# Layer B: new order of the dilated-attention units, a new home for the layer-1 memory keys and values, and the sample streams' operands

A Trainium2 kernel in Tile, reviewed for correctness before it was run.

## The reference

~~~python
import jax
import jax.numpy as jnp
from jax import lax
import numpy as np
D_MODEL = 1024
BATCH = 1
SEQ = 1024
DEPTH = 2
DEC_BATCH = 8
DEC_SEQ = 8
PAST_LEN = 1024
PAGE_SIZE = 128
N_A_LAYERS = DEPTH // 2
N_B_LAYERS = DEPTH - N_A_LAYERS
MIX_WIDTH = D_MODEL
MEM_HEADS = 4
MEM_HEAD_DIM = 64
MEM_WIDTH = MEM_HEADS * MEM_HEAD_DIM
N_MEM = 256
MAIN_WIDTH = MIX_WIDTH - MEM_WIDTH
RET_HEADS = 6
RET_HEAD_DIM = MAIN_WIDTH // RET_HEADS
RET_CHUNK = 128
DIL_PAIRS = ((128, 1), (512, 4), (2048, 16))
GROUP_HEADS = 4
DIL_HEADS = GROUP_HEADS * len(DIL_PAIRS)
DIL_HEAD_DIM = MAIN_WIDTH // DIL_HEADS
FFN_HIDDEN = -((-8 * D_MODEL) // (3 * 256)) * 256
ROPE_THETA = 10000.0
LN_EPS = 1e-5
ALPHA = (2 * DEPTH) ** 0.25
BETA = (8 * DEPTH) ** -0.25
kernel_name = 'yoco_retention_dilated_attn_step'
def layer_norm(x, g, b):
    xf = x.astype(jnp.float32)
    mu = jnp.mean(xf, -1, keepdims=True)
    var = jnp.mean(jnp.square(xf - mu), -1, keepdims=True)
    y = (xf - mu) * lax.rsqrt(var + LN_EPS) * g.astype(jnp.float32) + b.astype(jnp.float32)
    return y.astype(x.dtype)
def deepnorm_residual(x, h, g, b):
    return layer_norm(ALPHA * x + h, g, b)
def swiglu_ffn(x, w_in, w_out):
    gate, up = jnp.split(x @ w_in, 2, axis=-1)
    return (jax.nn.silu(gate) * up) @ w_out
def rope(x, pos):
    d = x.shape[-1]
    inv = ROPE_THETA ** (-jnp.arange(0, d, 2, dtype=jnp.float32) / d)
    ang = pos[:, None] * inv[None, :]
    cos = jnp.cos(ang)[:, None, :]
    sin = jnp.sin(ang)[:, None, :]
    xf = x.astype(jnp.float32)
    x1, x2 = xf[..., : d // 2], xf[..., d // 2:]
    return jnp.concatenate([x1 * cos - x2 * sin, x2 * cos + x1 * sin], -1).astype(x.dtype)
def project_memory_kv(mem, w):
    b, n, _ = mem.shape
    return (mem @ w).reshape(b, n, 2, MEM_HEADS, MEM_HEAD_DIM)
def memory_attention(q, mem_kv):
    b, s = q.shape[0], q.shape[1]
    sc = jnp.einsum('bshd,bnhd->bhsn', q, mem_kv[:, :, 0]).astype(jnp.float32) * MEM_HEAD_DIM ** -0.5
    p = jax.nn.softmax(sc, axis=-1).astype(q.dtype)
    o = jnp.einsum('bhsn,bnhd->bshd', p, mem_kv[:, :, 1])
    return o.reshape(b, s, MEM_WIDTH)
def retention_log_decay():
    return jnp.log1p(-jnp.exp2(-5.0 - jnp.arange(RET_HEADS, dtype=jnp.float32)))
def retention_inputs(x, w_in, pos):
    b, s, _ = x.shape
    q, k, v, gate, qm = jnp.split(x @ w_in, [MAIN_WIDTH, 2 * MAIN_WIDTH, 3 * MAIN_WIDTH, 4 * MAIN_WIDTH], axis=-1)
    heads = lambda t: t.reshape(b, s, RET_HEADS, RET_HEAD_DIM)
    q = rope(heads(q), pos)
    k = rope(heads(k), pos) * RET_HEAD_DIM ** -0.5
    tr = lambda t: t.astype(jnp.float32).transpose(0, 2, 1, 3)
    return tr(q), tr(k), tr(heads(v)), gate, qm.reshape(b, s, MEM_HEADS, MEM_HEAD_DIM)
def retention_chunk(q, k, v, state, log_g):
    c = q.shape[2]
    i = jnp.arange(c, dtype=jnp.float32)
    diff = i[:, None] - i[None, :]
    lg = log_g[:, None, None]
    decay = jnp.where(diff >= 0, jnp.exp(jnp.maximum(diff, 0.0) * lg), 0.0)
    inner = jnp.einsum('bhqk,bhkv->bhqv', jnp.einsum('bhqd,bhkd->bhqk', q, k) * decay, v)
    cross = jnp.einsum('bhqd,bhdv->bhqv', q, state) * jnp.exp((i[None, :, None] + 1.0) * lg)
    k_dec = k * jnp.exp((c - 1.0 - i)[None, :, None] * lg)
    new_state = jnp.exp(c * lg) * state + jnp.einsum('bhkd,bhkv->bhdv', k_dec, v)
    return inner + cross, new_state
def retention_prompt(q, k, v, log_g):
    b, h, s, dk = q.shape
    dv = v.shape[-1]
    nc = s // RET_CHUNK
    blocks = lambda t: t.reshape(b, h, nc, RET_CHUNK, t.shape[-1]).transpose(2, 0, 1, 3, 4)
    def step(state, qkv):
        qc, kc, vc = qkv
        o, state = retention_chunk(qc, kc, vc, state, log_g)
        return state, o
    state0 = jnp.zeros((b, h, dk, dv), jnp.float32)
    state, o = lax.scan(step, state0, (blocks(q), blocks(k), blocks(v)))
    return o.transpose(1, 2, 0, 3, 4).reshape(b, h, s, dv), state
def retention_output(o, gate):
    b, h, s, dv = o.shape
    mu = jnp.mean(o, -1, keepdims=True)
    var = jnp.mean(jnp.square(o - mu), -1, keepdims=True)
    on = ((o - mu) * lax.rsqrt(var + LN_EPS)).transpose(0, 2, 1, 3).reshape(b, s, h * dv)
    return jax.nn.silu(gate) * on.astype(gate.dtype)
def dilated_inputs(x, w_in, pos):
    b, s, _ = x.shape
    q, qm = jnp.split(x @ w_in, [MAIN_WIDTH], axis=-1)
    q = rope(q.reshape(b, s, DIL_HEADS, DIL_HEAD_DIM), pos)
    return q, qm.reshape(b, s, MEM_HEADS, MEM_HEAD_DIM)
def shared_kv(x, w_kv, pos):
    b, s, _ = x.shape
    kv = (x @ w_kv).reshape(b, s, 2, DIL_HEADS, DIL_HEAD_DIM)
    return jnp.stack([rope(kv[:, :, 0], pos), kv[:, :, 1]], axis=2)
def dilated_prompt(q, k, v, window, dil):
    b, s, hg, d = q.shape
    blk = window // dil
    m = s // dil
    nb = -(-m // blk)
    mp = nb * blk
    def to_blocks(t):
        t = t.reshape(b, m, dil, hg, d).transpose(0, 2, 1, 3, 4)
        t = jnp.pad(t, ((0, 0), (0, 0), (0, mp - m), (0, 0), (0, 0)))
        return t.reshape(b, dil, nb, blk, hg, d)
    def with_prev(t):
        prev = jnp.concatenate([jnp.zeros_like(t[:, :, :1]), t[:, :, :-1]], axis=2)
        return jnp.concatenate([prev, t], axis=3)
    qb = to_blocks(q)
    kk = with_prev(to_blocks(k))
    vv = with_prev(to_blocks(v))
    sc = jnp.einsum('brcqhd,brckhd->brchqk', qb, kk).astype(jnp.float32) * d ** -0.5
    qi = jnp.arange(blk)[:, None]
    kj = jnp.arange(2 * blk)[None, :]
    delta = qi + blk - kj
    band = (delta >= 0) & (delta <= blk)
    valid = band[None] & ((jnp.arange(nb)[:, None, None] > 0) | (kj >= blk)[None])
    sc = jnp.where(valid[:, None], sc, -jnp.inf)
    lse = jax.nn.logsumexp(sc, axis=-1)
    p = jnp.exp(sc - lse[..., None]).astype(v.dtype)
    o = jnp.einsum('brchqk,brckhd->brcqhd', p, vv)
    def from_blocks(t):
        t = t.reshape((b, dil, mp) + t.shape[4:])[:, :, :m]
        t = jnp.swapaxes(t, 1, 2)
        return t.reshape((b, s) + t.shape[3:])
    return from_blocks(o), from_blocks(lse.transpose(0, 1, 2, 4, 3))
def dilated_sample(q, kv_all, window, dil, n_buf):
    t = q.shape[1]
    d = q.shape[-1]
    n = window // dil + 1
    idx = n_buf + jnp.arange(t)[:, None] - dil * jnp.arange(n)[None, :]
    valid = idx >= 0
    kg = kv_all[:, jnp.maximum(idx, 0)]
    sc = jnp.einsum('bthd,btjhd->bhtj', q, kg[:, :, :, 0]).astype(jnp.float32) * d ** -0.5
    sc = jnp.where(valid[None, None], sc, -jnp.inf)
    lse = jax.nn.logsumexp(sc, axis=-1)
    p = jnp.exp(sc - lse[..., None]).astype(q.dtype)
    o = jnp.einsum('bhtj,btjhd->bthd', p, kg[:, :, :, 1])
    return o, lse.transpose(0, 2, 1)
def combine_groups(outs, lses):
    o = jnp.stack(outs, axis=2)
    w = jax.nn.softmax(jnp.stack(lses, axis=2), axis=2)
    o = o * w[..., None].astype(o.dtype)
    return o.reshape(o.shape[0], o.shape[1], -1)
def setup_inputs(seed: int = 0) -> dict:
    key = jax.random.key(seed)
    ks = jax.random.split(key, 20)
    nrm = lambda k, shape, scale=1.0: scale * jax.random.normal(k, shape, jnp.float32)
    d = D_MODEL
    return {
        'x_prompt': nrm(ks[0], (BATCH, SEQ, d)),
        'x_sample': nrm(ks[1], (DEC_BATCH, DEC_SEQ, d)),
        'mem_prompt': nrm(ks[2], (BATCH, N_MEM, d)),
        'cache_mem_kv': nrm(ks[3], (DEPTH, DEC_BATCH, N_MEM, 2, MEM_HEADS, MEM_HEAD_DIM)),
        'state_ret': nrm(ks[4], (N_A_LAYERS, DEC_BATCH, RET_HEADS, RET_HEAD_DIM, RET_HEAD_DIM)),
        'cache_win_kv_g1': nrm(ks[5], (DEC_BATCH, min(DIL_PAIRS[0][0], PAST_LEN), 2, GROUP_HEADS, DIL_HEAD_DIM)),
        'cache_win_kv_g2': nrm(ks[6], (DEC_BATCH, min(DIL_PAIRS[1][0], PAST_LEN), 2, GROUP_HEADS, DIL_HEAD_DIM)),
        'cache_win_kv_g3': nrm(ks[7], (DEC_BATCH, min(DIL_PAIRS[2][0], PAST_LEN), 2, GROUP_HEADS, DIL_HEAD_DIM)),
        'w_in_a': nrm(ks[8], (N_A_LAYERS, d, 4 * MAIN_WIDTH + MEM_WIDTH), d ** -0.5),
        'w_in_b': nrm(ks[9], (N_B_LAYERS, d, MAIN_WIDTH + MEM_WIDTH), d ** -0.5),
        'w_out': nrm(ks[10], (DEPTH, MIX_WIDTH, d), BETA * MIX_WIDTH ** -0.5),
        'w_kv_shared': nrm(ks[11], (d, 2 * MAIN_WIDTH), d ** -0.5),
        'w_mem_kv': nrm(ks[12], (DEPTH, d, 2 * MEM_WIDTH), d ** -0.5),
        'ln_mix_g': 1.0 + nrm(ks[13], (DEPTH, d), 0.02),
        'ln_mix_b': nrm(ks[14], (DEPTH, d), 0.02),
        'ln_ffn_g': 1.0 + nrm(ks[15], (DEPTH, d), 0.02),
        'ln_ffn_b': nrm(ks[16], (DEPTH, d), 0.02),
        'w_ffn_in': nrm(ks[17], (DEPTH, d, 2 * FFN_HIDDEN), d ** -0.5),
        'w_ffn_out': nrm(ks[18], (DEPTH, FFN_HIDDEN, d), BETA * FFN_HIDDEN ** -0.5),
    }
def reference(x_prompt, x_sample, mem_prompt, cache_mem_kv, state_ret, cache_win_kv_g1,
              cache_win_kv_g2, cache_win_kv_g3, w_in_a, w_in_b, w_out, w_kv_shared, w_mem_kv,
              ln_mix_g, ln_mix_b, ln_ffn_g, ln_ffn_b, w_ffn_in, w_ffn_out):
    s = x_prompt.shape[1]
    t = x_sample.shape[1]
    pos_p = jnp.arange(s, dtype=jnp.float32)
    pos_s = PAST_LEN + jnp.arange(t, dtype=jnp.float32)
    log_g = retention_log_decay()
    win_caches = (cache_win_kv_g1, cache_win_kv_g2, cache_win_kv_g3)
    xp, xs = x_prompt, x_sample
    ret_p, ret_s, mem_kv_p = [], [], []
    for l in range(DEPTH):
        mkv_p = project_memory_kv(mem_prompt, w_mem_kv[l])
        mkv_s = cache_mem_kv[l]
        mem_kv_p.append(mkv_p)
        if l < N_A_LAYERS:
            q, k, v, gate, qm = retention_inputs(xp, w_in_a[l], pos_p)
            o, st = retention_prompt(q, k, v, log_g)
            mix_p = jnp.concatenate([retention_output(o, gate), memory_attention(qm, mkv_p)], -1)
            ret_p.append(st.astype(xp.dtype))
            q, k, v, gate, qm = retention_inputs(xs, w_in_a[l], pos_s)
            o, st = retention_chunk(q, k, v, state_ret[l].astype(jnp.float32), log_g)
            mix_s = jnp.concatenate([retention_output(o, gate), memory_attention(qm, mkv_s)], -1)
            ret_s.append(st.astype(state_ret.dtype))
        else:
            if l == N_A_LAYERS:
                kv_p = shared_kv(xp, w_kv_shared, pos_p)
                kv_s = shared_kv(xs, w_kv_shared, pos_s)
                win_p, win_s, kv_all_s = [], [], []
                for g, (window, _) in enumerate(DIL_PAIRS):
                    hs = slice(g * GROUP_HEADS, (g + 1) * GROUP_HEADS)
                    win_p.append(kv_p[:, s - min(window, s):, :, hs])
                    kva = jnp.concatenate([win_caches[g], kv_s[:, :, :, hs]], axis=1)
                    kv_all_s.append(kva)
                    win_s.append(kva[:, kva.shape[1] - min(window, kva.shape[1]):])
            bl = l - N_A_LAYERS
            q_p, qm_p = dilated_inputs(xp, w_in_b[bl], pos_p)
            q_s, qm_s = dilated_inputs(xs, w_in_b[bl], pos_s)
            outs_p, lses_p, outs_s, lses_s = [], [], [], []
            for g, (window, dil) in enumerate(DIL_PAIRS):
                hs = slice(g * GROUP_HEADS, (g + 1) * GROUP_HEADS)
                o, lse = dilated_prompt(q_p[:, :, hs], kv_p[:, :, 0, hs], kv_p[:, :, 1, hs], window, dil)
                outs_p.append(o)
                lses_p.append(lse)
                o, lse = dilated_sample(q_s[:, :, hs], kv_all_s[g], window, dil, win_caches[g].shape[1])
                outs_s.append(o)
                lses_s.append(lse)
            mix_p = jnp.concatenate([combine_groups(outs_p, lses_p), memory_attention(qm_p, mkv_p)], -1)
            mix_s = jnp.concatenate([combine_groups(outs_s, lses_s), memory_attention(qm_s, mkv_s)], -1)
        xp = deepnorm_residual(xp, mix_p @ w_out[l], ln_mix_g[l], ln_mix_b[l])
        xs = deepnorm_residual(xs, mix_s @ w_out[l], ln_mix_g[l], ln_mix_b[l])
        xp = deepnorm_residual(xp, swiglu_ffn(xp, w_ffn_in[l], w_ffn_out[l]), ln_ffn_g[l], ln_ffn_b[l])
        xs = deepnorm_residual(xs, swiglu_ffn(xs, w_ffn_in[l], w_ffn_out[l]), ln_ffn_g[l], ln_ffn_b[l])
    return (xp, xs, jnp.stack(ret_p), jnp.stack(ret_s), jnp.stack(mem_kv_p),
            win_p[0], win_p[1], win_p[2], win_s[0], win_s[1], win_s[2])
_drawn_inputs = setup_inputs
def setup_inputs(seed=0):
    import zlib
    import numpy as np
    out = dict(_drawn_inputs(seed))
    spreads = {}
    factors = {}
    for name, (base, spread) in spreads.items():
        noise = np.random.default_rng([zlib.crc32(name.encode()), seed]).standard_normal(out[name].shape)
        drawn = base * np.exp(spread * noise) if base else spread * noise
        out[name] = jnp.asarray(drawn.astype(out[name].dtype))
    for name, factor in factors.items():
        out[name] = (out[name] * factor).astype(out[name].dtype)
    return out
~~~

## The kernel before

This version passed the check below.

Parts that the change does not touch are left out, as marked.

~~~python
from collections import deque
from contextlib import ExitStack
import concourse.bass as bass
import concourse.tile as tile
from concourse import mybir
from concourse._compat import with_exitstack
F32 = mybir.dt.float32
F32R = mybir.dt.float32r
AF = mybir.ActivationFunctionType
ALU = mybir.AluOpType
AX = mybir.AxisListType
P = 128
D = 1024
KT = 8
NT = 1088
NP = 1024
CH = ((0, 512), (512, 256), (768, 320))
CT = (range(0, 4), range(4, 6), range(6, 9))
chunk_of = lambda T: 0 if T < 4 else 1 if T < 6 else 2
HID = 2816
NF = HID // P
GROUPS = ((0, 4), (4, 8), (8, 12), (12, 16), (16, 19), (19, 22))
ALPHA = 4.0 ** 0.25
EPS = 1e-5
NRH = 6
class Streams:
    def __init__(self, window):
        self.at = (3,)
        self.q, self.t, self.rate, self.credit, self.window = deque(), 0, 1.0, 0.0, window
    def add(self, gen, front=False, level=0):
        item = [gen, self.t, level]
        (self.q.appendleft if front else self.q.append)(item)
    def _advance(self, n, level=2):
        done, moved, seen = 0, True, set()
        while done < n and moved:
            moved, active = False, 0
            for item in list(self.q):
                if item[2] > level:
                    continue
                if callable(item[1]):
# ... lines 41 to 44 left out
                if active > self.window:
                    break
                if id(item) in seen or item[1] > self.t:
                    continue
                seen.add(id(item))
# ... lines 50 to 59 left out
    def tick(self):
        self.t += 1
        self.credit = min(self.credit + self.rate, 2 * self.rate + 1)
        if self.credit >= 1:
            self.credit -= self._advance(int(self.credit))
    def until(self, cond, level=2):
        while not cond():
            assert self.q
            self.t += 1
            for up in range(level, 3):
                if self._advance(self.window, up) or not all(item[2] > up or callable(item[1]) for item in self.q):
                    break
@with_exitstack
def trunk(ctx: ExitStack, tc: tile.TileContext, A: dict, O: dict, g128, g8):
    nc = tc.nc
    pool = lambda name, bufs, **kw: ctx.enter_context(tc.tile_pool(name=name, bufs=bufs, **kw))
# ... lines 76 to 86 left out
    S = Streams(3)
    LNY = ((1, 5, 2), (3, 11, 5), (4, 7, 2))
    LAZY = (14, 14)
    RT = (2.3, 3.0, 1.0, 4.25, 4.25, 2.5)
    LAST = (((1,), (2,)), ((2,), (1,)))
    TK = ((3,), (2, 5), (1, 3, 5), (4,))
    BG = (120, 126, 128)
    PA = (6, 4)
    WIN_ = (5, 4)
    SR = (2, 1)
    SY = (2, 3)
    RY = (2, 2, 5)
    done = set()
    def wait(*keys):
        if not all(k in done for k in keys):
            yield lambda: all(k in done for k in keys)
    def locked(gen):
        while "bank" in done:
            yield lambda: "bank" not in done
        done.add("bank")
        yield from gen
        done.discard("bank")
    def slot(shape, dt=F32, name="slot"):
        return slots.tile(shape, dt, tag="slot", name=name)
    def rt(shape, name="rt"):
        return tp.tile(shape, F32, tag="rt", name=name)
    def bank(name="bank"):
        return pa.tile([P, 512], F32, tag="pa", name=name)
    def dbank(name="pd"):
        return pd.tile([P, 512], F32, tag="pd", name=name)
    def small(n, name):
        return sm.tile([P, n], F32, tag=f"sm{n}", name=name, bufs=12 if n <= 8 else 4)
# ... lines 119 to 122 left out
    def tt(out, a, b, op, eng=None):
        (eng or nc.vector).tensor_tensor(out=out, in0=a, in1=b, op=op)
    kmain = cp.tile([P, 276], F32, name="kmain")
    dma(kmain, A["k_main"])
# ... lines 127 to 129 left out
    kdecs = kmain[:, 262:268]
    bm = kmain[:, 268:276]
    xh = cp.tile([P, KT, NT], F32R, name="xh")
    xl = cp.tile([P, KT, NT], F32R, name="xl")
    mx = cp.tile([P, KT, NT], F32, name="mx")
    xhf = xh.bitcast(F32)
    xlf = xl.bitcast(F32)
    qz = cp.tile([P, 576], F32, name="qz")
    nc.gpsimd.memset(qz, 0.0)
    lnp = cp.tile([P, 64], F32, name="lnp")
    negh = cp.tile([P, 8], F32, name="negh")
    nc.gpsimd.memset(negh, -0.5)
    LATE = 4
    WI, WB, WKV = A["w_in_a"][0], A["w_in_b"][0], A["w_kv_shared"]
    SFD = (0, 1, 2, 4, 6)
    UNITS = ((2, 0), (1, 0), (0, 0), (2, 1), (1, 1), (0, 1))
    plan = []
    def unit_off(gi, j):
        return gi * 256 + j * P
    def add_plan(key, *src, kt=KT, m=P):
        plan.append((key, src, kt, m))
    for l in range(2):
        for u in range(4):
            add_plan(("mkv", l, u), A["w_mem_kv"][l, :, u * P:(u + 1) * P])
    for l in range(2):
        if l == 0:
            for j in range(2):
                add_plan(("qm", 0, j), WI[:, 3072 + j * P:3072 + (j + 1) * P])
            for h in range(NRH):
                for nm, col in (("V", 1536), ("K", 768), ("Q", 0), ("G", 2304)):
                    if nm != "G" or h < LATE:
                        add_plan((nm, h), WI[:, col + h * P:col + (h + 1) * P])
            for h in range(LATE, NRH):
                add_plan(("G", h), WI[:, 2304 + h * P:2304 + (h + 1) * P])
        else:
            for j in range(2):
                add_plan(("qm", 1, j), WB[:, 768 + j * P:768 + (j + 1) * P])
            for gi, j in UNITS:
                off = unit_off(gi, j)
                add_plan(("Vb", gi, j), WKV[:, 768 + off:768 + off + P])
# ... lines 170 to 174 left out
        for blk in range(2):
            for gi, (f0, f1) in enumerate(GROUPS):
                for f in range(f0, f1):
                    add_plan(("sf", l, blk, f), *(A["w_ffn_in"][l, :, o + f * P:o + (f + 1) * P] for o in (0, HID)))
                for c in range(2 if blk == 1 and f1 == NF else 1):
                    for m in range(0, KT, 2):
                        add_plan(("fo", l, blk, gi, c, m), A["w_ffn_out"][l, f0 * P:f1 * P, m * P:(m + 2) * P], kt=f1 - f0, m=2 * P)
    raws, ready_pieces = {}, deque()
    at = {"next": 0, "raw": 0, "entry": 0, "piece": 0}
    def load_raw(i):
        key, srcs, kt, m = plan[i]
        raws[i] = []
        for q, src in enumerate(srcs):
            own = q or (key[0] == "fo" and key[-1] % 4 == 2)
            t = slot([P, KT * P], F32, "rawu") if own else wraw.tile([P, KT * P], F32, tag="raw", name="raw")
            at["dma"] = dma(t[:, :kt * m].rearrange("p (k m) -> p k m", k=kt), src.rearrange("(k p) m -> p k m", p=P)).ins
            raws[i].append(t)
    def halves(src, kt, eng):
        wh = wsp.tile([P, 4, P], F32R, tag="wh", name="wh")[:, :kt]
        wl = wsp.tile([P, 4, P], F32R, tag="wl", name="wl")[:, :kt]
# ... lines 195 to 200 left out
    def emit_piece():
# ... lines 202 to 207 left out
        if key[0] == "sf":
            k4 = lambda t: t.rearrange("p (k m) -> p k m", m=P)
            g1, g2, u1, u2 = (k4(t[:, o:o + 512]) for t in r[:2] for o in (0, 512))
            eng = nc.vector if j in SFD else nc.gpsimd
# ... lines 212 to 244 left out
    def prefetch(n):
        while len(ready_pieces) < n and at["entry"] < len(plan):
            emit_piece()
    def piece(ahead):
# ... lines 249 to 252 left out
    held = []
    def weights(key, ahead=None, keep=False):
        assert plan[at["next"]][0] == key, (plan[at["next"]][0], key)
        at["next"] += 1
# ... lines 257 to 262 left out
    def dense(out, w, rhs, kt=KT):
        for k in range(kt):
            rh, rl = rhs(k)
            wh, wl = (t[:, k % 4, :] for t in w[k // 4])
            mm(out, lhsT=wl, rhs=rh, start=(k == 0), stop=False)
            mm(out, lhsT=wh, rhs=rl, start=False, stop=False)
            mm(out, lhsT=wh, rhs=rh, start=False, stop=(k == kt - 1))
            if k in S.at and kt == KT:
                S.tick()
    def dense_x(w, c):
        c0, n = CH[c]
        ps = dbank()
        dense(ps[:, :n], w, lambda k: (xh[:, k, c0:c0 + n], xl[:, k, c0:c0 + n]))
        return ps[:, :n]
    def v_tiles(V, src, tiles):
# ... lines 278 to 280 left out
            nc.tensor.transpose(b[:a.shape[1], i * P:(i + 1) * P], a, ident)
        full = [T for T in tiles if T < 8]
        n = len(full)
        if n:
            acopy(V[:, full[0]:full[0] + n, :], b[:, :n * P].rearrange("p (i d) -> p i d", i=n))
        if n < len(tiles):
            nc.vector.tensor_copy(V[:64, 8, :], b[:64, n * P:(n + 1) * P])
    def v_chunk(V, w, c):
        c0, n = CH[c]
        ps = dense_x(w, c)
        vT = rt([P, 512], "vT")[:, :n]
        acopy(vT, ps)
        S.tick()
        v_tiles(V, lambda T: vT[:, T * P - c0:min(T * P - c0 + P, n)], CT[c])
    mkv_scr = dr.tile([P, 1536], F32, name="mkv_scr")
    MB = ((4, 5), (3, 1))
    def mkv_view(l):
        return mx[:, MB[l][0], 0:1024].rearrange("p (t c) -> p t c", t=2)
    def mkt_view(l):
        return mx[:, MB[l][1], 0:512].rearrange("p (j n) -> p j n", j=2)
    def mem_load():
        sts = []
        for t in range(2):
            st = slot([P, D], F32, "mst")
            dma(st, A["mem_prompt"][0, t * P:(t + 1) * P, :])
            sts.append(st)
        return sts
    def mem_front(sts):
        mh = [slot([P, 4, 256], F32R, "mh") for _ in range(2)]
        ml = [slot([P, 4, 256], F32R, "ml") for _ in range(2)]
        for t in range(2):
# ... lines 312 to 319 left out
    def mem_kv(l, mh, ml, kt, dst):
        vT = slot([P, 2, 256], F32, "mvT")
        acc = [bank("mkvt") for _ in range(2)]
        for u in range(4):
            w = weights(("mkv", l, u))
            ps = dbank()
            dense(ps[:, :256], w, lambda k: (mh[k // 4][:, k % 4, :], ml[k // 4][:, k % 4, :]))
            t = kt[:, u, :] if u < 2 else vT[:, u - 2, :]
            acopy(t, ps[:, :256])
# ... lines 329 to 380 left out
    def mem_prompt(l, T, kv, kt):
        yield from wait(("qm", l, chunk_of(T)))
        ts_ = slice(T * P, (T + 1) * P)
        for j in range(2):
            ssum = small(2, "mss")
            sb = [bank("S"), bank("S")]
            for h in range(2):
                hs = slice(h * 64, (h + 1) * 64)
                mm(sb[h][:, :256], lhsT=mx[hs, 6 + j, ts_], rhs=kt[hs, j, :], start=True, stop=True)
            nm = small(2, "mnm")
            Pt = rt([P, 2, 256], "mp")
            for h in range(2):
                nc.vector.tensor_reduce(out=nm[:, h:h + 1], in_=sb[h][:, :256], op=ALU.max, axis=AX.X, negate=True)
                nc.scalar.activation(Pt[:, h, :], sb[h][:, :256], AF.Exp, bias=nm[:, h:h + 1],
                                     accum_out=ssum[:, h:h + 1])
            rs = small(2, "mrs")
# ... lines 397 to 406 left out
            yield 1
            ob = bank("mo")
            for t in range(2):
                for h in range(2):
                    v0 = 256 + (2 * j + h) * 64
                    mm(ob[h * 64:(h + 1) * 64, :P], lhsT=kv[:, t, v0:v0 + 64], rhs=pT[:, (2 * h + t) * P:(2 * h + t + 1) * P],
                       start=(t == 0), stop=(t == 1))
            acopy(mx[:, 6 + j, ts_], ob[:, :P])
            yield 1
        done.add(("memT", l, T))
    def mem_sample(l):
        yield from wait(("qm", l, 2))
        work = mx[:, MB[l][1], 512:1024]
        qbd = work.rearrange("p (j b x) -> p j b x", j=2, b=8)
        nc.gpsimd.memset(work, 0.0)
        for j in range(2):
            for h in range(2):
                hs = slice(h * 64, (h + 1) * 64)
                x0 = (2 * j + h) * 8
                nc.vector.tensor_copy(qbd[hs, j, :, x0:x0 + 8], mx[hs, 6 + j, NP:NT].rearrange("p (b t) -> p b t", b=8))
        cache = A["cache_mem_kv"][l].rearrange("b (t p) a h d -> b p t a (h d)", p=P)
        def load(b, a):
# ... lines 429 to 435 left out
        sb = pa.tile([P, 512], F32, tag="pst", name="mstb", bufs=1)
        nxt = [load(0, 0), load(1, 0)]
        for b in range(0, 8, 2):
# ... lines 439 to 448 left out
            for j in range(2):
                for i in range(2):
                    rows, cols = place(b + i)
                    mm(sb[rows, cols], lhsT=qbd[:, j, b + i], rhs=kTs[i][:, j * 256:(j + 1) * 256], start=(j == 0), stop=(j == 1))
        s3 = sb.rearrange("p (f n) -> p f n", f=2)
        nm = small(2, "snm")
        nc.vector.tensor_reduce(out=nm, in_=s3, op=ALU.max, axis=AX.X, negate=True)
# ... lines 456 to 471 left out
        ob = pa.tile([P, 512], F32, tag="pst", name="mso", bufs=1)
# ... lines 473 to 572 left out
    BLK = (((0, 512),), ((512, 256), (768, 320)))
    BCH = ((0,), (1, 2))
# ... lines 575 to 609 left out
    HALF = ((0, 256), (512, 288))
# ... lines 611 to 614 left out
    def combine_x(l, blk):
        yield from wait(*[("ln", 0, l, c) for c in BCH[blk]], ("gates", l, 0) if blk else ("moved", l, 1))
        c0, n = HALF[blk]
        XH, XL = x_sums(blk)
# ... lines 619 to 646 left out
    def new_bank(i):
        if sets["use"]:
            return bank("gb")
        return dbank() if i % 4 < 3 else pa.tile([P, 512], F32, tag="pst", name="gp", bufs=1)
    def ffn(l, background):
        def gates(blk, f, last):
            n = HALF[blk][1]
            XH, XL = x_sums(blk)
# ... lines 655 to 665 left out
            A_, B_, C_, D_ = (new_bank(i)[:, :n] for i in range(4))
# ... lines 667 to 753 left out
    def y_out(c, grow, brow):
        if c == 0:
            yield from wait(("y", 0, 1))
            yield LAZY[1]
        tiles = [(T, P if T < 8 else 64) for T in CT[c]]
        for some in ([[t] for t in tiles] if c == 0 else [tiles]):
            yield from y_tiles(c, some, grow, brow)
    def y_tiles(c, tiles, grow, brow):
        end = (c,) == LAST[1][1]
        st, st6, src = {}, {}, {}
        for half in range(2):
            yield from wait(("y", c, half))
            hs = slice(half * 512, half * 512 + 512)
            for T, n in tiles:
# ... lines 768 to 802 left out
    def layer_a():
# ... lines 804 to 825 left out
        for h in range(NRH):
            if h == LATE:
                S.until(lambda: all(("memT", 0, T) in done for T in range(8)) and ("mems", 0) in done)
            V = slot([P, 9, P], F32, "V")
# ... lines 830 to 854 left out
    def retention(h, qT, kT, V, dmat, dq):
        DT = dmat[:, h * P:(h + 1) * P]
        DTs = dmat[:64, 768 + h * 64:768 + (h + 1) * 64]
        prev = None
        for c in range(3):
            yield from wait(("Q", h, c))
            yield RY[0] if h < RY[2] else 1
            c0, n = CH[c]
# ... lines 863 to 917 left out
            if samp:
                o = ob[:64, 256:384]
                mm(o, lhsT=sd[:64, 256:320], rhs=V[:64, 8, :], start=True, stop=False)
                for b in range(8):
                    mm(o, lhsT=qz[:, b * 64:(b + 1) * 64], rhs=stt[b // 4][:, b % 4, :], start=False, stop=(b == 7))
            if samp:
                vms = [rt([P, 4, P], "vmask") for _ in range(2)]
# ... lines 925 to 931 left out
            for i, r in rows:
                nc.vector.bn_stats(out=st6[:r, i * 6:(i + 1) * 6], in_=ob[:r, i * P:(i + 1) * P])
            for i, r in rows:
                nc.vector.bn_aggr(out=mv[:r, i * 2:(i + 1) * 2], in_=st6[:r, i * 6:(i + 1) * 6])
# ... lines 936 to 939 left out
            for i, r in rows:
                nc.vector.tensor_scalar(on[:r, i * P:(i + 1) * P], ob[:r, i * P:(i + 1) * P], mv[:r, 2 * i:2 * i + 1], rr[:r, i:i + 1],
                                        op0=ALU.subtract, op1=ALU.mult)
            yield RY[1] if h < RY[2] else 1
# ... lines 944 to 951 left out
            if h < LATE:
                yield from wait(("G", h, c))
            otb = bank("rot")
            for i, r in rows:
# ... lines 956 to 961 left out
    scr_q = [[dr.tile([64, P], F32, name=f"scr_q{g}{j}") for j in range(2)] for g in range(2)]
    scr_m = [[dr.tile([NP, 4], F32, name=f"scr_m{g}{j}") for j in range(2)] for g in range(2)]
    WIN = ("win1", "win2", "win3")
    WINS = ("wins1", "wins2", "wins3")
    NEWROW = (120, 504, 1024)
    CACHE = ("cache_win_kv_g1", "cache_win_kv_g2", "cache_win_kv_g3")
    DIL = (1, 4, 8)
# ... lines 969 to 1021 left out
    def layer_b():
# ... lines 1023 to 1037 left out
        kv, kt = mkv_view(1), mkt_view(1)
        dma(mx[:, MB[1][0], 0:1024], mkv_scr[:, 0:1024])
        dma(mx[:, MB[1][1], 0:512], mkv_scr[:, 1024:1536])
        def proj_k(gi, dst, scale, w, c):
            c0, n = CH[c]
            ps = dense_x(w, c)
            npr = min(n, NP - c0)
            dil = DIL[gi]
            t1 = rt([P, 512], "t1")[:, :n]
# ... lines 1047 to 1049 left out
            else:
                o = perm(dst[:, 0:NP], gi)[:, c0 // dil:(c0 + npr) // dil, :]
                tt(o, t1[:, :npr].rearrange("p (x r) -> p x r", r=dil), sw[:, :npr].rearrange("p (x r) -> p x r", r=dil), ALU.add)
                if n > npr:
                    tt(dst[:, NP:NT], t1[:, npr:n], sw[:, npr:n], ALU.add)
            S.tick()
        def unit(gi, j):
            u = gi * 2 + j
            V = slot([P, 9, P], F32, "V")
            Kt = slot([P, NT], F32, "Kt")
            Qt = mx[:, u, :]
            if gi > 0:
                w = weights(("Vb", gi, j))
                dil = DIL[gi]
                for c in range(3):
                    c0, n = CH[c]
                    ps = dense_x(w, c)
                    npr = min(n, NP - c0)
                    acopy(perm(Qt[:, 0:NP], gi)[:, c0 // dil:(c0 + npr) // dil, :], ps[:, :npr].rearrange("p (x r) -> p x r", r=dil))
                    if n > npr:
                        acopy(Qt[:, NP:NT], ps[:, npr:n])
                    S.tick()
                w = weights(("Kb", gi, j))
                for c in range(3):
                    proj_k(gi, Kt, 1.0, w, c)
                    v_tiles(V, lambda T: Qt[:, T * P:min(T * P + P, NT)], CT[c])
                w = weights(("Qb", gi, j))
                for c in range(3):
                    proj_k(gi, Qt, 0.125, w, c)
                S.add(row_scores(gi, j, Qt))
                S.add(caches(gi, j, Kt, V))
                ost = slot([P, 1056], F32, "ost")
                oo = ost[:, 0:NP].rearrange("p (x r) -> p r x", r=dil)
                om = ost[:, NP:1056].rearrange("p (t s) -> p t s", t=8)
                for T in range(8):
                    r, x0 = (T // 2, T % 2 * P) if gi == 1 else (T, 0)
                    S.add(attend(gi, j, T, Qt, Kt, V, oo[:, r, x0:x0 + P], om[:, T, :]))
                S.add(spill(gi, j, ost[:, 0:NP], om))
                S.add(locked(sample(gi, j, Kt, Qt, V)), level=1)
            else:
                wv, wk, wq = weights(("Vb", gi, j), 0), weights(("Kb", gi, j), 0, True), weights(("Qb", gi, j), 0, True)
                for c in range(3):
                    v_chunk(V, wv, c)
                    proj_k(gi, Kt, 1.0, wk, c)
                    proj_k(gi, Qt, 0.125, wq, c)
                    S.add(local_chunk(j, c, Qt, Kt, V), level=1 if j and c else 0)
                S.add(locked(sample(gi, j, Kt, Qt, V)), level=1)
                S.add(merge_sample(j), level=1)
                S.add(caches(gi, j, Kt, V), level=1)
        def caches(gi, j, Kt, V):
            win_rows(gi, j, 1, V[:, 0:8, :], None)
            new_rows(gi, j, 1, V[:64, 8, :])
            kn = rt([64, P], "kn")
            bk = bank("kns")
            nc.tensor.transpose(bk[:64, :P], Kt[:, NP:NT], ident)
            acopy(kn, bk[:64, :P])
            new_rows(gi, j, 0, kn)
            yield 0
            tiles = {0: [7], 1: [1, 3, 5, 7], 2: list(range(8))}[gi]
            for q in range(0, len(tiles), 4):
                sub = tiles[q:q + 4]
                b = bank("kto")
                for i, T in enumerate(sub):
                    nc.tensor.transpose(b[:, i * P:(i + 1) * P], Kt[:, T * P:(T + 1) * P], ident)
                st = rt([P, 4, P], "ksto")
                acopy(st[:, :len(sub)], b[:, :len(sub) * P].rearrange("p (i d) -> p i d", d=P))
                win_rows(gi, j, 0, st, sub)
                yield 0
            done.add(("caches", gi, j))
        def attend(gi, j, T, Qt, Kt, V, oo, om):
            if gi == 0:
                t0, mask = (T - 1, band) if T > 0 else (0, band[:, P:])
# ... lines 1122 to 1126 left out
            nt = nk // P
            sb = [bank("S"), bank("S")]
            for h in range(2):
                f = slice(h * 64, (h + 1) * 64)
                mm(sb[h][:, :nk], lhsT=Qt[f, T * P:(T + 1) * P], rhs=Kt[f, t0 * P:t0 * P + nk], start=True, stop=True)
            Pt = rt([P, 2, 256], "bp")
            for h in range(2):
                nc.vector.tensor_tensor_reduce(out=Pt[:, h, :nk], in0=sb[h][:, :nk], in1=mask, scale=1.0, scalar=-3.0e38,
                                               op0=ALU.add, op1=ALU.max, accum_out=om[:, h:h + 1])
            nm = small(2, "bnm")
# ... lines 1137 to 1146 left out
            yield 1
            ob = bank("bo")
            for t in range(nt):
                for h in range(2):
                    hs = slice(h * 64, (h + 1) * 64)
                    mm(ob[hs, :P], lhsT=V[:, t0 + t, hs], rhs=pT[:, (h * nt + t) * P:(h * nt + t + 1) * P],
                       start=(t == 0), stop=(t == nt - 1))
            acopy(oo, ob[:, :P])
            done.add(("att", gi, j, T))
        def spill(gi, j, oo, om):
            yield from wait(*[("att", gi, j, T) for T in range(8)])
            if gi == 1:
                dstm = scr_m[0][j].rearrange("(c i r) d -> i c r d", c=2, r=4)
                for cb in range(2):
                    dma(dstm[:, cb], om[:, cb::2, :])
            else:
                dma(scr_m[1][j].rearrange("(i u) d -> i u d", u=8), om)
            nc.gpsimd.tensor_copy(mx[:, gi * 2 + j, 0:NP], oo)
            done.add(("spill", gi, j))
        def local_chunk(j, c, Qt, Kt, V):
            yield from wait(("spill", 1, j), ("spill", 2, j), *([("merge", j, c - 1)] if c else []))
            tiles = [T for T in CT[c] if T < 8]
            T0 = tiles[0]
            n = len(tiles)
            ts_ = slice(T0 * P, (T0 + n) * P)
            res = []
            for g in range(3):
                rm = small(16, f"rm{g}")[:, :4 * n].rearrange("p (t s) -> p t s", t=n)
                if g:
                    dma(rm, scr_m[g - 1][j][ts_].rearrange("(t p) d -> p t d", p=P))
                res.append(rm)
            gens = [attend(0, j, T, Qt, Kt, V, Qt[:, T * P:(T + 1) * P], res[0][:, i, :]) for i, T in enumerate(tiles)]
            while gens:
                for g in gens[:2]:
                    try:
                        next(g)
# ... lines 1183 to 1197 left out
            for g in range(3):
# ... lines 1199 to 1203 left out
                yield 0
            done.add(("merge", j, c))
        def factors(ms, ss, a, b):
            f = [small(8, f"f{g}") for g in range(3)]
            vw = lambda t: t[:, :a * b].rearrange("p (a b) -> p a b", a=a)
            M, den, tmp = vw(small(8, "fM")), vw(small(8, "fden")), vw(small(8, "ftmp"))
            tt(M, ms[0], ms[1], ALU.max)
# ... lines 1211 to 1215 left out
            for g in range(3):
                e = vw(f[g])
                if g == 0:
                    tt(den, e, ss[g], ALU.mult)
                else:
                    tt(tmp, e, ss[g], ALU.mult)
                    tt(den, den, tmp, ALU.add)
            nc.vector.reciprocal(den, den)
# ... lines 1224 to 1227 left out
        def row_scores(gi, j, Qt):
            while "rows" in done:
                yield lambda: "rows" not in done
            done.add("rows")
            sT = sm.tile([P, P], F32, tag="sT", name="sT", bufs=2)
            sTs[gi, j] = sT
            s5 = sT.rearrange("p (t b h e) -> p t b h e", t=4, b=8, h=2)
            bq = bank("sqt")
            nc.vector.tensor_copy(sT[:, 0:64].rearrange("p (b t e) -> p t b e", b=8, t=4), q_tokens(gi, Qt[:, NP:NT]))
            nc.tensor.transpose(bq[:64, :P], sT[:, 0:64], ident)
            qn = rt([64, P], "sqn")
# ... lines 1239 to 1249 left out
                    for e in range(2):
                        dma(kc[e * 64:(e + 1) * 64], v[e][:, hf])
                dma(qb.rearrange("p t e d -> p (t e d)"), scr_q[gi - 1][j][r0:r0 + 4].rearrange("(o r) d -> o (r d)", o=1).to_broadcast([P, 512]))
                return kc, qb
            yield 1
            nxt = load(0)
            for i in range(16):
                (kc, qb), nxt = nxt, load(i + 1) if i < 15 else None
                yield SR[i % 2]
                tt(qb, qb, bc(kc, 2, [P, 2, 2, P]), ALU.mult)
                b, hf = i // 2, slice(i % 2 * 2, i % 2 * 2 + 2)
                for h in range(2):
                    nc.vector.tensor_reduce(out=s5[:, hf, b, h, :], in_=qb[:, :, :, h * 64:(h + 1) * 64], op=ALU.add, axis=AX.X)
            done.discard("rows")
            done.add(("rows", gi, j))
        def sample(gi, j, Kt, Qt, V):
            u = gi * 2 + j
            qs = quads(gi)
            m, ssum = osamp[:, u, 128:129], osamp[:, u, 129:130]
            if gi == 0 or (gi, j) == (2, 1):
                nc.gpsimd.memset(zz[:, 0:288], 0.0)
            qc = rt([P, P], "qc")
            nc.gpsimd.memset(qc, 0.0)
            pieces = spread(gi, zz)
            for h in range(2):
                hs = slice(h * 64, (h + 1) * 64)
                nc.vector.tensor_copy(q_rows(gi, qc, h)[hs], q_tokens(gi, Qt[hs, NP:NT]))
            if gi:
                yield from wait(("rows", gi, j))
                sT = sTs.pop((gi, j))
                yield 1
                sb = pa.tile([P, 512], F32, tag="pst", name="stb", bufs=1)
                mm(sb[:, P:192], lhsT=qc, rhs=Kt[:, NP:NT], start=True, stop=True)
                nc.tensor.transpose(sb[:, 0:P], sT, ident)
            else:
                acopy(pieces, as_pieces(gi, qc))
                nxt = load_quad(gi, qs[0], 0, j, "kc")
                sb = pa.tile([P, 512], F32, tag="pst", name="stb", bufs=1)
                yield 1
            for q, quad in enumerate(qs if gi == 0 else ()):
                kc, nxt = nxt, load_quad(gi, qs[q + 1], 0, j, "kc") if q + 1 < len(qs) else None
                kb = bank("kb")
                for i in range(4):
                    nc.tensor.transpose(kb[:, i * P:(i + 1) * P], kc[:, i, :], ident)
                kT = rt([P, 512], "kT")
                acopy(kT, kb)
                yield SY[0]
                if q == 0:
                    mm(sb[:, P:192], lhsT=qc, rhs=Kt[:, NP:NT], start=True, stop=True)
                for i, (b, t) in enumerate(quad):
                    wq, rows = window(gi, zz, b, t)
                    mm(sb[rows, 0:P], lhsT=wq, rhs=kT[:, i * P:(i + 1) * P], start=(q == 0), stop=(q == len(qs) - 1))
            nxt = load_quad(gi, qs[0], 1, j, "vc")
            pp = rt([P, 192], "spp")
            nc.vector.tensor_tensor_reduce(out=pp, in0=sb[:, :192], in1=msamp[:, gi, :], scale=1.0, scalar=-3.0e38, op0=ALU.add,
                                           op1=ALU.max, accum_out=m)
            nm = small(2, "snm")
            nc.vector.tensor_scalar(nm[:, :1], m, -1.0, None, op0=ALU.mult)
            nc.scalar.activation(pp, pp, AF.Exp, bias=nm[:, :1], accum_out=ssum)
            yield SY[1]
            pb = bank("spt")
            nc.tensor.transpose(pb[:, :P], pp[:, :P], ident)
            nc.tensor.transpose(pb[:64, P:256], pp[:, P:192], ident)
            acopy(pieces, as_pieces(gi, pb[:, :P]))
            pn = rt([64, P], "spn")
            nc.vector.tensor_copy(pn, pb[:64, P:256])
            yield 1
            ob = pa.tile([P, 512], F32, tag="pst", name="sob", bufs=1)[:, :P]
            mm(ob, lhsT=pn, rhs=V[:64, 8, :], start=True, stop=False)
            for q, quad in enumerate(qs):
                vc, nxt = nxt, load_quad(gi, qs[q + 1], 1, j, "vc") if q + 1 < len(qs) else None
                for i, (b, t) in enumerate(quad):
                    wp, rows = window(gi, zz, b, t)
                    mm(ob[rows], lhsT=wp, rhs=vc[:, i, :], start=False, stop=(q == len(qs) - 1))
                yield 0
            acopy(osamp[:, u, 0:P], ob)
            done.add(("ss", u))
        def merge_sample(j):
            yield from wait(*[("ss", g * 2 + j) for g in range(3)])
            pb = bank("smp")
            for g in (1, 2):
                mm(pb[:, (g - 1) * 256:(g - 1) * 256 + 130], lhsT=perm_rows[:, g - 1], rhs=osamp[:, g * 2 + j, 0:130], start=True, stop=True)
            o = [osamp[:, j, 0:130], pb[:, 0:130], pb[:, 256:386]]
            f = factors([t[:, 128:129].unsqueeze(2) for t in o], [t[:, 129:130].unsqueeze(2) for t in o], 1, 1)
            on = rt([P, 3, P], "smo")
            for g in range(3):
                nc.vector.tensor_scalar(on[:, g], o[g][:, 0:P], f[g][:, 0:1], None, op0=ALU.mult)
            yield 1
            tb = bank("smt")
            for g in range(3):
                nc.tensor.transpose(tb[:, g * P:(g + 1) * P], on[:, g], ident)
            t5 = tb[:, :3 * P].rearrange("p (g b h t) -> p g b h t", g=3, b=8, h=2)
            for h in range(2):
                hs = slice(h * 64, (h + 1) * 64)
                acopy(mx[hs, j:6:2, NP:NT].rearrange("p g (b t) -> p g b t", b=8), t5[hs, :, :, h, :])
            done.add(("msamp", j))
        qm_dense(1)
        for T in range(8):
            S.add(mem_prompt(1, T, kv, kt))
        S.add(locked(mem_sample(1)))
        for gi, j in UNITS:
            if gi == 1 and j == 1:
                S.until(lambda: all(("memT", 1, T) in done for T in range(8)) and ("mems", 1) in done)
            unit(gi, j)
    def ln_params():
        st = rt([64, P], "lnst")
        for i, nm in enumerate(("ln_mix_g", "ln_mix_b", "ln_ffn_g", "ln_ffn_b")):
            dma(st[i * 16:(i + 1) * 16, :], A[nm].rearrange("l (k p) -> (l k) p", p=P))
        b = bank("lnt")
        nc.tensor.transpose(b[:, :64], st, ident[:64, :64])
        nc.vector.tensor_copy(lnp, b[:, :64])
    def cache_copies():
        for gi, keep in ((0, 120), (1, 504), (2, 1024)):
            src, dst = A[CACHE[gi]], O[WINS[gi]]
            skip = src.shape[1] - keep
            for b in range(8):
                step = BG[gi]
# ... lines 1367 to 1386 left out
    ln_params()
    S.until(lambda: ("x", 2) in done)
    S.rate, S.at = RT[1], TK[0]
    qm_dense(0)
    for T in range(8):
        S.add(mem_prompt(0, T, kv, kt))
    S.add(locked(mem_sample(0)))
    layer_a()
    S.rate = RT[2]
    out_proj(0, lambda c: [("ret", h, c) for h in range(NRH)] + [("memT", 0, T) for T in range(8)] + [("mems", 0)])
    ffn(0, background)
    S.until(lambda: ("ln", 1, 0, 1) in done and ("ln", 1, 0, 2) in done and ("xparts", 0) in done)
    S.rate, S.at, S.window = RT[3], TK[1], WIN_[0]
    layer_b()
    S.rate, S.window = RT[4], WIN_[1]
    out_proj(1, lambda c: [("merge", j, c) for j in range(2)] + [k for j in range(2) for k in (("caches", 0, j), ("msamp", j)) if c == 2])
    S.rate, S.window = RT[5], 3
    ffn(1, background)
    S.until(lambda: not S.q)
    assert bg["done"] == len(copies)
_INS = ["x_prompt", "x_sample", "mem_prompt", "cache_mem_kv", "state_ret", "cache_win_kv_g1", "cache_win_kv_g2", "cache_win_kv_g3",
        "w_in_a", "w_in_b", "w_out", "w_kv_shared", "w_mem_kv", "ln_mix_g", "ln_mix_b", "ln_ffn_g", "ln_ffn_b", "w_ffn_in", "w_ffn_out"]
_OUTS = [("y_p", (1, 1024, 1024)), ("y_s", (8, 8, 1024)), ("st_p", (1, 1, 6, 128, 128)), ("st_s", (1, 8, 6, 128, 128)),
         ("mem", (2, 1, 256, 2, 4, 64)), ("win1", (1, 128, 2, 4, 64)), ("win2", (1, 512, 2, 4, 64)), ("win3", (1, 1024, 2, 4, 64)),
         ("wins1", (8, 128, 2, 4, 64)), ("wins2", (8, 512, 2, 4, 64)), ("wins3", (8, 1032, 2, 4, 64))]
def _tables():
    import numpy as np
    f = np.float32
    pos = np.concatenate([np.arange(1024), 1024 + np.tile(np.arange(8), 8)]).astype(f)
    lg = np.log1p(-np.exp2(f(-5.0) - np.arange(6, dtype=f))).astype(f)
    def rope(d):
# ... lines 1418 to 1422 left out
        return np.cos(ang)[row].astype(f), (np.sin(ang)[row] * sign[:, None]).astype(f)
    ex = lambda a: np.exp(a.astype(f).astype(np.float64))
    sc = 128.0 ** -0.5
    i = np.arange(128)
# ... lines 1427 to 1436 left out
    for h in range(6):
# ... lines 1438 to 1442 left out
        ka[:, 2176 + 1152 + h * 128:2176 + 1152 + (h + 1) * 128] = ex((i + 1.0).astype(f) * lg[h])[None, :]
    cb, sb = rope(64)
    kb = np.zeros((128, 2 * 1088 + 1216), f)
    kb[:, :1088], kb[:, 1088:2176] = cb, sb
    neg = f(-1.0e30)
    row = np.arange(128)
    four, sample, e = row // 32, row % 32 // 4, row % 2
    tokens = (row % 8, four + 4 * e, 2 * four + e)
    samples = (row // 16, sample, sample)
    nb, nt = s // 8, s % 8
    m = np.full((128, 3, 192), neg, f)
# ... lines 1454 to 1474 left out
def kernel(**inputs):
    import numpy as _np
    import concourse.bacc as _bacc
    from concourse.bass_utils import run_bass_kernel_spmd as _run
    main, ka, kb, g128, g8 = _tables()
    nc = _bacc.Bacc("TRN2", target_bir_lowering=False, num_devices=1)
    arrays, A, O = {}, {}, {}
    given = {n: _np.ascontiguousarray(inputs[n]) for n in _INS}
    given.update(k_main=main, k_a=ka, k_b=kb)
    for name, a in given.items():
        arrays[f"in_{name}_dram"] = a
        A[name] = nc.dram_tensor(f"in_{name}_dram", a.shape, mybir.dt.from_np(a.dtype), kind="ExternalInput").ap()
    for name, shape in _OUTS:
        O[name] = nc.dram_tensor(f"out_{name}_dram", shape, F32, kind="ExternalOutput").ap()
# ... lines 1489 to 1493 left out
~~~

## The change

The four units of the wide groups (`gi` 2 and 1) now run back to back, and the two local units `(0, 0)` and `(0, 1)` come last. The layer-1 memory keys and values move to `mx` rows 0 and 1, which no unit needs until then. Each wide unit copies its 64 new key columns and 64 new value rows into `qz`, which is idle after retention. The late `sample` stream therefore no longer keeps the big `Kt` and `V` slots alive.

~~~diff
--- before.py
+++ after.py
@@ -141,9 +141,9 @@
     nc.gpsimd.memset(negh, -0.5)
     LATE = 4
     WI, WB, WKV = A["w_in_a"][0], A["w_in_b"][0], A["w_kv_shared"]
     SFD = (0, 1, 2, 4, 6)
-    UNITS = ((2, 0), (1, 0), (0, 0), (2, 1), (1, 1), (0, 1))
+    UNITS = ((2, 0), (1, 0), (2, 1), (1, 1), (0, 0), (0, 1))
     plan = []
     def unit_off(gi, j):
         return gi * 256 + j * P
     def add_plan(key, *src, kt=KT, m=P):
@@ -292,9 +292,9 @@
         acopy(vT, ps)
         S.tick()
         v_tiles(V, lambda T: vT[:, T * P - c0:min(T * P - c0 + P, n)], CT[c])
     mkv_scr = dr.tile([P, 1536], F32, name="mkv_scr")
-    MB = ((4, 5), (3, 1))
+    MB = ((4, 5), (0, 1))
     def mkv_view(l):
         return mx[:, MB[l][0], 0:1024].rearrange("p (t c) -> p t c", t=2)
     def mkt_view(l):
         return mx[:, MB[l][1], 0:512].rearrange("p (j n) -> p j n", j=2)
@@ -1075,8 +1075,15 @@
                     v_tiles(V, lambda T: Qt[:, T * P:min(T * P + P, NT)], CT[c])
                 w = weights(("Qb", gi, j))
                 for c in range(3):
                     proj_k(gi, Qt, 0.125, w, c)
+                i = UNITS.index((gi, j))
+                if i == 3:
+                    S.until(lambda: ("ss", UNITS[0][0] * 2 + UNITS[0][1]) in done)
+                o = i % 3 * 192
+                knew, vnew = qz[:, o:o + 64], qz[:64, o + 64:o + 192]
+                nc.vector.tensor_copy(knew, Kt[:, NP:NT])
+                acopy(vnew, V[:64, 8, :])
                 S.add(row_scores(gi, j, Qt))
                 S.add(caches(gi, j, Kt, V))
                 ost = slot([P, 1056], F32, "ost")
                 oo = ost[:, 0:NP].rearrange("p (x r) -> p r x", r=dil)
@@ -1084,17 +1091,17 @@
                 for T in range(8):
                     r, x0 = (T // 2, T % 2 * P) if gi == 1 else (T, 0)
                     S.add(attend(gi, j, T, Qt, Kt, V, oo[:, r, x0:x0 + P], om[:, T, :]))
                 S.add(spill(gi, j, ost[:, 0:NP], om))
-                S.add(locked(sample(gi, j, Kt, Qt, V)), level=1)
+                S.add(locked(sample(gi, j, knew, Qt, vnew)), level=1)
             else:
                 wv, wk, wq = weights(("Vb", gi, j), 0), weights(("Kb", gi, j), 0, True), weights(("Qb", gi, j), 0, True)
                 for c in range(3):
                     v_chunk(V, wv, c)
                     proj_k(gi, Kt, 1.0, wk, c)
                     proj_k(gi, Qt, 0.125, wq, c)
                     S.add(local_chunk(j, c, Qt, Kt, V), level=1 if j and c else 0)
-                S.add(locked(sample(gi, j, Kt, Qt, V)), level=1)
+                S.add(locked(sample(gi, j, Kt[:, NP:NT], Qt, V[:64, 8, :])), level=1)
                 S.add(merge_sample(j), level=1)
                 S.add(caches(gi, j, Kt, V), level=1)
         def caches(gi, j, Kt, V):
             win_rows(gi, j, 1, V[:, 0:8, :], None)
@@ -1163,9 +1170,9 @@
                 dma(scr_m[1][j].rearrange("(i u) d -> i u d", u=8), om)
             nc.gpsimd.tensor_copy(mx[:, gi * 2 + j, 0:NP], oo)
             done.add(("spill", gi, j))
         def local_chunk(j, c, Qt, Kt, V):
-            yield from wait(("spill", 1, j), ("spill", 2, j), *([("merge", j, c - 1)] if c else []))
+            yield from wait(("spill", 1, j), ("spill", 2, j), *([("merge", j, c - 1)] if c else [("merge", 0, 2)] if j else []))
             tiles = [T for T in CT[c] if T < 8]
             T0 = tiles[0]
             n = len(tiles)
             ts_ = slice(T0 * P, (T0 + n) * P)
@@ -1261,13 +1268,13 @@
                 for h in range(2):
                     nc.vector.tensor_reduce(out=s5[:, hf, b, h, :], in_=qb[:, :, :, h * 64:(h + 1) * 64], op=ALU.add, axis=AX.X)
             done.discard("rows")
             done.add(("rows", gi, j))
-        def sample(gi, j, Kt, Qt, V):
+        def sample(gi, j, kn, Qt, vn):
             u = gi * 2 + j
             qs = quads(gi)
             m, ssum = osamp[:, u, 128:129], osamp[:, u, 129:130]
-            if gi == 0 or (gi, j) == (2, 1):
+            if gi == 0:
                 nc.gpsimd.memset(zz[:, 0:288], 0.0)
             qc = rt([P, P], "qc")
             nc.gpsimd.memset(qc, 0.0)
             pieces = spread(gi, zz)
@@ -1278,9 +1285,9 @@
                 yield from wait(("rows", gi, j))
                 sT = sTs.pop((gi, j))
                 yield 1
                 sb = pa.tile([P, 512], F32, tag="pst", name="stb", bufs=1)
-                mm(sb[:, P:192], lhsT=qc, rhs=Kt[:, NP:NT], start=True, stop=True)
+                mm(sb[:, P:192], lhsT=qc, rhs=kn, start=True, stop=True)
                 nc.tensor.transpose(sb[:, 0:P], sT, ident)
             else:
                 acopy(pieces, as_pieces(gi, qc))
                 nxt = load_quad(gi, qs[0], 0, j, "kc")
@@ -1294,9 +1301,9 @@
                 kT = rt([P, 512], "kT")
                 acopy(kT, kb)
                 yield SY[0]
                 if q == 0:
-                    mm(sb[:, P:192], lhsT=qc, rhs=Kt[:, NP:NT], start=True, stop=True)
+                    mm(sb[:, P:192], lhsT=qc, rhs=kn, start=True, stop=True)
                 for i, (b, t) in enumerate(quad):
                     wq, rows = window(gi, zz, b, t)
                     mm(sb[rows, 0:P], lhsT=wq, rhs=kT[:, i * P:(i + 1) * P], start=(q == 0), stop=(q == len(qs) - 1))
             nxt = load_quad(gi, qs[0], 1, j, "vc")
@@ -1314,9 +1321,9 @@
             pn = rt([64, P], "spn")
             nc.vector.tensor_copy(pn, pb[:64, P:256])
             yield 1
             ob = pa.tile([P, 512], F32, tag="pst", name="sob", bufs=1)[:, :P]
-            mm(ob, lhsT=pn, rhs=V[:64, 8, :], start=True, stop=False)
+            mm(ob, lhsT=pn, rhs=vn, start=True, stop=False)
             for q, quad in enumerate(qs):
                 vc, nxt = nxt, load_quad(gi, qs[q + 1], 1, j, "vc") if q + 1 < len(qs) else None
                 for i, (b, t) in enumerate(quad):
                     wp, rows = window(gi, zz, b, t)
@@ -1347,9 +1354,9 @@
         for T in range(8):
             S.add(mem_prompt(1, T, kv, kt))
         S.add(locked(mem_sample(1)))
         for gi, j in UNITS:
-            if gi == 1 and j == 1:
+            if gi == 0 and j == 0:
                 S.until(lambda: all(("memT", 1, T) in done for T in range(8)) and ("mems", 1) in done)
             unit(gi, j)
     def ln_params():
         st = rt([64, P], "lnst")
~~~

## The check

The check is the build for the chip, then a run in the instruction-level simulator with its race detector on. The run must end, and the outputs must be finite and agree with the reference within bounds. The ways it can end:

A. it passes
B. a data race: two accesses to the same memory (SBUF, PSUM or DRAM) that nothing orders, a PSUM bank conflict among them
C. a semaphore race: a wait that different increments can meet, or an increment or clear that is not ordered with a wait and can change what the wait sees
D. deadlock or hang: instructions wait on each other for ever, whether the build finds the cycle, the simulator stops, or the run times out
E. NaN or inf turns up in an output or on the way
F. wrong values: finite, but they differ from the reference by more than the check allows
G. a read of memory that was never written or still holds another tile's data, or an access out of bounds
H. the build refuses the kernel: no space, an operand or instruction that the hardware rules do not allow, or a check of the builder such as low-precision accumulation
I. the chip stops the program with an error

## The review, before the run

**`mx` rows.** `u = gi*2+j` gives the rows 4, 2, 5, 3, 0, 1 in the new order. `MB[1] = (0, 1)` puts the memory values in row 0 columns 0:1024, the keys in row 1 columns 0:512, and `work` in row 1 columns 512:1024. Only `(0, 0)` and `(0, 1)` overwrite these rows. The gate `if gi == 0 and j == 0: S.until(... memT ... mems ...)` stands before both, so every memory read is emitted first.

Row 0 is now written at the start of `layer_b`. Row 3 was written there before, over the same columns, after the same wait on the layer norms. Nothing visible makes row 0 special. `merge_sample` writes only columns `NP:NT`.

**`qz` as storage.** It holds 576 columns, which is three places of 192. The wide units have `i` = 0, 1, 2, 3 and offsets 0, 192, 384, 0. Keys take 64 columns and values 128, so the places do not overlap.

The only reuse is at `i == 3`, behind `S.until(lambda: ("ss", 4) in done)`. That key is set after `sample(2, 0)` has emitted both its `kn` and `vn` matmuls, so the overwrite follows the reads in program order and is tracked. Retention is finished because `out_proj(0, ...)` waits for every `("ret", h, c)`.

Could `zz` be `qz`? The wide groups write 32 pieces of four columns, each read through a 32-column window. That needs at least 1024 columns, so `zz` cannot fit in 576. A hidden use of `qz` in layer B is the remaining doubt.

**Operands.** `knew` is [128, 64] and `vnew` is [64, 128]. Both are F32 and start at partition 0, like the slices they replace. `Kt[:, NP:NT]` and `V[:64, 8, :]` are written by the third chunk of the `Kb` loop, before the copies. `sample` has no other use of `Kt` or `V`.

**`zz` clearing.** The old order went from `(2, 0)` to `(1, 0)` without a clear, so the two wide layouts agree. All wide samples now precede the local ones. The `locked` streams take "bank" in queue order, so `sample(0, 0)` cannot overtake `sample(1, 1)`. The dropped `(2, 1)` memset is not needed, and `gi == 0` still clears 0:288.

**Pool capacity.** `sm16` has 4 buffers and each `local_chunk` takes 3. Two chunks at once would need 6. The new wait on `("merge", 0, 2)` serialises `j = 1` behind `j = 0`, and that key is always set.

`factors` takes 6 of the 12 `sm8` buffers, so one local chunk and one `merge_sample` fit together.

The `slot` tag gets easier. Wide `V` and `Kt` now end with `attend` and `caches`, so the middle holds about 3 + 2 tiles and the end at most about 7. The old order reached the same number with samples pending.

For `rt`, a local chunk can now overlap `attend(1, 1, T)`. Formerly it overlapped `attend(2, 1, T)`, so the peak is alike.

**Least trusted: `sT`, `bufs=2`.** Four `row_scores` now follow one another, and nothing explicit orders the third behind `sample(2, 0)`. If it ran first, its `rt` tile would wait on `sT`, while the sample's `qc` would queue behind that tile, and the build would find a deadlock.

`row_scores(2, 1)` starts only after unit `(2, 1)`'s nine dense passes (about 27 ticks) and after `row_scores(1, 0)` releases "rows" (at least 24 ticks). `sample(2, 0)` stands earlier in the queue and reads `sT` one tick after its rows are ready. `mem_sample(1)`, which holds "bank" first, starts a whole unit earlier. The margin is over 20 ticks, and the later pairs have the same spacing.

**Waits.** No wait closes a cycle: `merge(0, 2)` depends on the `j = 0` spills and merges only. `plan` is built from `UNITS`, so the key assertion in `weights` holds. Two three-weight units in a row do not overlap in program order.

**Numerics.** The same operations run on the same values.

Chances: A 0.74, B 0.02, C 0.01, D 0.10, E 0.01, F 0.06, G 0.02, H 0.03, I 0.01.

Forecast: A.

## The result

The version passed the check.

## An earlier try

An earlier version of this change deadlocked:

~~~text
DeadlockException: Deadlock detected!
Tile mixl_20165 (needed by I-20167, InstTensorTensor from kernel.py::124) is waiting for a slot of tag 'slot' of pool 'slots' (bufs=10); all of that tag's slots are held by Kt_18487, Kt_19288, V_18486, V_19287, cosB_15232, masks_15234, mixh_20164, osamp_15238, sinB_15233, zz_15240.
Tile rm2_19852 (needed by I-19853, InstDMACopy from kernel.py::1180) is waiting for a slot of tag 'sm16' of pool 'sm' (bufs=4); all of that tag's slots are held by rm0_19582, rm1_19583, rm1_19850, rm2_19585.
Tile S_19872 (needed by I-19874, InstMatmult from kernel.py::1135) is waiting for a slot of tag 'pa' of pool 'pa' (bufs=4); all of that tag's slots are held by S_19854, S_19855, S_19871, spt_19865.
Tile pd_20226 (needed by I-20227, InstMatmult from kernel.py::267) is waiting for a slot of tag 'pd' (without tag= or offset=, a tile's tag is its name) of pool 'pd' (bufs=3); all of that tag's slots are held by pd_19815, pd_19915, pd_20018.
[cut]
~~~

From that version to this one:

~~~diff
--- before.py
+++ after.py
@@ -1070,19 +1070,22 @@
                         acopy(Qt[:, NP:NT], ps[:, npr:n])
                     S.tick()
                 w = weights(("Kb", gi, j))
                 for c in range(3):
                     proj_k(gi, Kt, 1.0, w, c)
                     v_tiles(V, lambda T: Qt[:, T * P:min(T * P + P, NT)], CT[c])
                 w = weights(("Qb", gi, j))
                 for c in range(3):
                     proj_k(gi, Qt, 0.125, w, c)
-                o = UNITS.index((gi, j)) % 3 * 192
+                i = UNITS.index((gi, j))
+                if i == 3:
+                    S.until(lambda: ("ss", UNITS[0][0] * 2 + UNITS[0][1]) in done)
+                o = i % 3 * 192
                 knew, vnew = qz[:, o:o + 64], qz[:64, o + 64:o + 192]
                 nc.vector.tensor_copy(knew, Kt[:, NP:NT])
                 acopy(vnew, V[:64, 8, :])
                 S.add(row_scores(gi, j, Qt))
                 S.add(caches(gi, j, Kt, V))
                 ost = slot([P, 1056], F32, "ost")
                 oo = ost[:, 0:NP].rearrange("p (x r) -> p r x", r=dil)
                 om = ost[:, NP:1056].rearrange("p (t s) -> p t s", t=8)
                 for T in range(8):
@@ -1162,19 +1165,19 @@
             if gi == 1:
                 dstm = scr_m[0][j].rearrange("(c i r) d -> i c r d", c=2, r=4)
                 for cb in range(2):
                     dma(dstm[:, cb], om[:, cb::2, :])
             else:
                 dma(scr_m[1][j].rearrange("(i u) d -> i u d", u=8), om)
             nc.gpsimd.tensor_copy(mx[:, gi * 2 + j, 0:NP], oo)
             done.add(("spill", gi, j))
         def local_chunk(j, c, Qt, Kt, V):
-            yield from wait(("spill", 1, j), ("spill", 2, j), *([("merge", j, c - 1)] if c else []))
+            yield from wait(("spill", 1, j), ("spill", 2, j), *([("merge", j, c - 1)] if c else [("merge", 0, 2)] if j else []))
             tiles = [T for T in CT[c] if T < 8]
             T0 = tiles[0]
             n = len(tiles)
             ts_ = slice(T0 * P, (T0 + n) * P)
             res = []
             for g in range(3):
                 rm = small(16, f"rm{g}")[:, :4 * n].rearrange("p (t s) -> p t s", t=n)
                 if g:
                     dma(rm, scr_m[g - 1][j][ts_].rearrange("(t p) d -> p t d", p=P))
~~~

## Which parts matter

Each of these was run through the same check:

- the change without its part at lines 1096 to 1167 (from `S.add(locked(sample(gi, j, Kt, Qt, V)), level=1)`) of the kernel before: was refused by the build ("AssertionError: matmul output free dimension mismatch: expected 1088 (rhs free dimension), but got 64 /   line 64, in tick: self.credit -= self._advance(int(self.credit)) /   line 51, in _advance: step = next(item[0])")

## Why

**Two local chunks in `sm16`.** One `local_chunk` makes `rm0`, `rm1` and `rm2`, and `small(16, ...)` gives that tag four buffers. Two chunks in flight need six.

Within one `j` the key `("merge", j, c - 1)` already puts a chunk's tiles after the whole code of the chunk before it. Between `j = 0` and `j = 1` the old unit order gave a delay: the `j = 1` chunk waits for `("spill", 1, 1)` and `("spill", 2, 1)`, and those units came after unit `(0, 0)`. In the new order both wide `j = 1` units precede the local ones, so that wait delays little.

The earlier try shows the result. By tile number, `rm0_19582`, `rm1_19583` and `rm2_19585` come first, then `rm1_19850`, `rm2_19852`, `S_19854` and `S_19855`, then `spt_19865`, `S_19871` and `S_19872`. The first three and `rm1_19850` fill the tag. `rm2_19852`, later in code order, waits for a slot that they hold.

`rm0` is first written by `attend`, through `accum_out=om[:, h:h+1]`, after the loads of `rm1` and `rm2`. If `S_19854` and `S_19855` belong to the younger chunk, as their numbers suggest, their reductions must wait behind `rm2_19852`. They keep two of the four `pa` banks meanwhile, and `S_19872` waits for a bank. If the older chunk's remaining code lies behind that shortage, that closes the cycle. The left-out lines and the cut listing do not show which chunk `S_19871` and `S_19872` serve. The waits on `mixl_20165` and `pd_20226` come later in code order and look like consequences.

The passing version adds `[("merge", 0, 2)] if j else []`. The key is set only after the last `j = 0` chunk has emitted its merge, so the older tiles can be freed without any code of the younger chunk. Waiting for `("merge", 0, 0)` instead would leave later `j = 0` chunks free to overlap (not run).

**Places in `qz`.** Four wide units share three places: `o = i % 3 * 192` gives 0, 192, 384, 0. Each holds 64 key and 128 value columns. `if i == 3: S.until(... ("ss", 4) ...)`, written through `UNITS[0]`, puts the overwrite after both matmuls of `sample(2, 0)` in code order. Without it a late sample could read the keys and values of unit `(1, 1)`, which Tile would take as the intended order (not run alone). Both repairs came together, so the runs do not separate their effects.

**`mx` rows.** `MB[1] = (0, 1)` uses rows that, of the six units, only the two local ones take as `Qt`, and the gate `if gi == 0 and j == 0` precedes both. With row 3 kept and the gate moved, unit `(1, 1)` could have overwritten memory values before their last read in code order (not run).

**Operands of `sample`.** The function now takes slices: `knew` and `vnew`, or `Kt[:, NP:NT]` and `V[:64, 8, :]`. The run without lines 1096 to 1167 restores the whole `Kt` in the local call, and the build refused it: 1088 columns against 64. That part also drops the `("merge", 0, 2)` wait, but the shape check came first, so this run says nothing about the wait.

**`zz` and `sT`.** All wide samples now precede the local ones, so the memset for `(2, 1)` has no local data to clear. The listing shows `zz_15240` as a tile of tag `slot`, separate from `qz`. No explicit key orders the third `row_scores` behind `sample(2, 0)` over the two `sT` buffers. The pass shows only that this schedule suits them.

## On a chip

The pass comes from the simulator; no run on a chip and no timing is shown, so whether the new order helps speed is open. The Trainium skill's PSUM page says that accumulation groups which clear each other's bits give wrong numbers without an error; the diff leaves every `start` and `stop` flag as it was, so on the code's evidence the change adds no new case of that kind.

## The review in hindsight

The forecast was right. The step that bears on the earlier failure was: "`sm16` has 4 buffers and each `local_chunk` takes 3. Two chunks at once would need 6. The new wait on `("merge", 0, 2)` serialises `j = 1` behind `j = 0`". The earlier try failed with `sm16` full and `rm2_19852` waiting, which is the shortage counted there.

A second sound step was the reuse at `i == 3`: four units over three places, with the wait placed before the copy. No run shows what that wait does alone. The review's conclusion that `zz` is not `qz` was right, and the tile name in the listing agrees. Its column count rests on left-out lines and takes the 32-column windows as disjoint, which the printed code does not show.

One figure had thin support. The review wrote that the `slot` tag holds "at most about 7" at the end without listing the tiles. The earlier listing shows all ten held, five of them by tables and `zz` or `osamp`, four by two `Kt` and `V` pairs, and one by `mixh`. The allocations other than `Kt` and `V` are in left-out lines, and that listing belongs to the version that deadlocked.

The least trusted place, `sT`, is still ordered only by the schedule. No run shows it to be near a failure.

## What to carry to other kernels

When the order of work units changes, list the waits that used to keep two streams apart as a side effect of the old order, and check whether they still delay anything. For each tag with few buffers, multiply the tiles of one stream by the streams that can now be in flight. Where the product exceeds the buffers, look for a wait of the younger stream on a key set after the older one's last use, and check that this wait closes no cycle. When storage is rotated over fewer places than users, find the line that orders each reuse behind the last read in code order. When a helper starts to take slices instead of whole tiles, change every call.
